# A change to a kernel

A Trainium2 kernel in raw Bass. Each change is traced through the code before it is run; then its result is given, and at the end why.

## The inputs

From the reference program:

~~~python
D_MODEL = 1024
BATCH = 1
SEQ = 1024
DEPTH = 1
DEC_BATCH = 8
DEC_SEQ = 8
PAST_LEN = 2048
PAGE_SIZE = 128
N_HEADS = 8
N_KV_HEADS = 2
REP = N_HEADS // N_KV_HEADS
HEAD_DIM = 64
ATTN_WIDTH = N_HEADS * HEAD_DIM
KV_WIDTH = N_KV_HEADS * HEAD_DIM
WINDOW = 128
ATTN_BLOCK = WINDOW
ROT_DIM = HEAD_DIM // 4
ROPE_THETA = 500000.0
NEG_INF = -1e30
SSM_WIDTH = D_MODEL - ATTN_WIDTH
SSM_GROUP = 16
N_SSM_GROUPS = SSM_WIDTH // SSM_GROUP
SSM_STATE = 64
IN_WIDTH = ATTN_WIDTH + 2 * KV_WIDTH + SSM_WIDTH
PEER_HEADS = 8
N_KEYS = 128
N_EXPERTS = N_KEYS * N_KEYS
PEER_TOPK = 16
PEER_QDIM = 256
PEER_HALF = PEER_QDIM // 2
PEER_CHUNK = 128
RMS_EPS = 1e-5
kernel_name = 'hymba_swa_s5_peer_step'
~~~

The reference program's inputs, by name, type and shape:

~~~text
x_prompt: float32 [1, 1024, 1024]
x_sample: float32 [8, 8, 1024]
cache_k: float32 [1, 8, 128, 2, 64]
cache_v: float32 [1, 8, 128, 2, 64]
state_ssm_re: float32 [1, 8, 32, 64]
state_ssm_im: float32 [1, 8, 32, 64]
norm_mix: float32 [1, 1024]
w_in: float32 [1, 1024, 1280]
b_in: float32 [1, 1280]
attn_sinks: float32 [1, 8]
ssm_lam_re: float32 [1, 32, 64]
ssm_lam_im: float32 [1, 32, 64]
ssm_log_step: float32 [1, 32]
ssm_b_re: float32 [1, 32, 64, 16]
ssm_b_im: float32 [1, 32, 64, 16]
ssm_c_re: float32 [1, 32, 16, 64]
ssm_c_im: float32 [1, 32, 16, 64]
ssm_d: float32 [1, 512]
ssm_w_glu: float32 [1, 512, 512]
ssm_b_glu: float32 [1, 512]
norm_attn_out: float32 [1, 512]
norm_ssm_out: float32 [1, 512]
w_out: float32 [1, 1024, 1024]
norm_ffn: float32 [1, 1024]
peer_w_query: float32 [1, 1024, 2048]
peer_sub_keys: float32 [1, 8, 2, 128, 128]
peer_u: float32 [1, 16384, 1024]
peer_v: float32 [1, 16384, 1024]
norm_final: float32 [1024]
~~~

## The kernel

This version passes the check below. Parts that the changes do not touch are left out, as marked.

~~~python
from contextlib import ExitStack
import concourse.bass as bass
import numpy as np
from concourse import mybir
F32 = mybir.dt.float32
U32 = mybir.dt.uint32
ALU = mybir.AluOpType
ACT = mybir.ActivationFunctionType
AX = mybir.AxisListType
P = 128
D = 1024
KD = D // P
SEQ, NB, DEC = 1024, 8, 8
NS_ROWS = NB * DEC
PT = SEQ // P
ROWS_PAD = (PT + 1) * P
assert 2 * NS_ROWS == P
PAST = 2048
HEADS, KV, REP, HD = 8, 2, 4, 64
# ... lines 20 to 32 left out
EH, KEYS, TOPK, QH = 8, 128, 16, 128
# ... lines 34 to 41 left out
class Count:
    def __init__(self, sem, step=1):
        self.sem, self.step = sem, step
        self.first = 2 if step == 1 else 1
    def prime(self, eng):
        assert self.step == 1
        eng.sem_inc(self.sem, 1)
    def mark(self, ins):
        ins.then_inc(self.sem, 16 if self.step >= 16 else 1)
    def of(self, eng, t):
        if isinstance(t, int) and t + self.first <= 0:
            return
        eng.wait_ge(self.sem, (t + self.first) * self.step)
    def held(self, eng, t):
        self.of(eng, t)
        eng.nop(nofuse=True)
class Steps:
    def __init__(self, sem):
        self.sem, self.n = sem, 0
    def mark(self, ins):
        self.n += 1
        ins.then_inc(self.sem, 1)
        return self.n
    def chain(self, eng, ins):
        self.mark(ins)
        eng.wait_ge(self.sem, self.n)
class Core:
    def __init__(self, nc, ctx, sems):
        self.nc, self.ctx, self.sems = nc, ctx, sems
    def sb(self, name, shape, dt=F32):
        return self.ctx.enter_context(self.nc.sbuf_tensor(name, shape, dt))
    def ps(self, name, shape):
        return self.ctx.enter_context(self.nc.psum_tensor(name, shape, F32))
    def sem(self, name):
        self.sems.append(self.nc.alloc_semaphore(name=name))
        return self.sems[-1]
    def count(self, name, step=1):
        return Count(self.sem(name), step)
    def steps(self, name):
        return Steps(self.sem(name))
def bcast(ap, n, dim):
    shape = list(ap.shape)
    return ap.unsqueeze(dim).to_broadcast(shape[:dim] + [n] + shape[dim:])
def mix_tokens(nc, sems, a, s, shared, par):
    with ExitStack() as ctx:
# ... lines 87 to 100 left out
        qT = c.sb("qT", [P, REP, P])
# ... lines 102 to 115 left out
        X = c.ps("X", [P, 512])
        QK = SC[:, 2:4, :, :].rearrange("p b c n -> p (b c n)")
        SCf = SC[:, :, :, :].rearrange("p b c n -> p (b c n)")
        weights, late = c.sem("weights_in"), c.sem("late_in")
        w_in_in = [c.sem(f"w_in_in{b}") for b in range(3)]
        kept = c.sem("kv_out")
        zeroed = c.sem("zeroed_a")
        x_in = [c.sem("x_in_even"), c.sem("x_in_odd")]
# ... lines 124 to 132 left out
        W_COLS = ((0, 512), (512, U_COL), (U_COL, IN_W))
        def x_is_in(eng, t, p):
            eng.wait_ge(x_in[p], (t - p + 2) * 8)
        def steps(eng, step):
# ... lines 137 to 141 left out
        with nc.Block() as block:
            @block.sync
            def _(sp):
# ... lines 145 to 174 left out
                sp.dma_start(ident[:], a["ident"]).then_inc(weights, 16)
                sp.dma_start(g_mix[:], a["g_mix"]).then_inc(weights, 16)
                sp.dma_start(half[:], a["minus_half"]).then_inc(weights, 16)
                sp.dma_start(b_in[:], a["b_in"].to_broadcast([P, IN_W])).then_inc(weights, 16)
                w_rows = a["w_in"].rearrange("(k p) n -> p k n", p=P)
                for b in (2, 0, 1):
                    lo, hi = W_COLS[b]
                    sp.dma_start(w_in[:, :, lo:hi], w_rows[:, :, lo:hi]).then_inc(w_in_in[b], 16)
# ... lines 183 to 185 left out
                sp.dma_start(sink[:], a["sink"].to_broadcast([P, HEADS])).then_inc(late, 16)
# ... lines 187 to 204 left out
            def _(pool):
# ... lines 206 to 242 left out
                pool.wait_ge(weights, 16 * N_W)
# ... lines 244 to 249 left out
            def _(act):
# ... lines 251 to 257 left out
                def step(t, p, first=False, last=False):
# ... lines 259 to 267 left out
                    for h in range(HEADS):
                        nc.scalar.activation(pr[:, h, :], sc[:, h, :], ACT.Exp, bias=nm[:, h:h + 1],
                                             accum_out=rs[:, h:h + 1])
# ... lines 271 to 283 left out
            def _(dve):
# ... lines 285 to 371 left out
                dve.wait_ge(weights, 16 * N_W)
# ... lines 373 to 383 left out
            def _(pe):
# ... lines 385 to 393 left out
                def project(t):
                    k["xT_done"].of(pe, t)
                    for b in (2, 0, 1):
                        lo, hi = W_COLS[b]
# ... lines 398 to 456 left out
                pe.wait_ge(weights, 16 * N_W)
# ... lines 458 to 464 left out
class Once:
    def __init__(self, core, phase):
        self.core, self.phase, self.sems = core, phase, {}
    def __getitem__(self, name):
        if name not in self.sems:
            self.sems[name] = self.core.sem(f"{self.phase}_{name}")
        return self.sems[name]
def mix_samples(nc, sems, a, s, shared):
    with ExitStack() as ctx:
# ... lines 474 to 480 left out
        qT = c.sb("qT_s", [P, NB, REP, DEC])
# ... lines 482 to 499 left out
        xr_in = c.sem("xr_in_s")
        vn_in, qkv_in, back_in, stores = c.sem("vn_in"), c.sem("qkv_in"), c.sem("back_in"), c.sem("stores_s")
# ... lines 502 to 508 left out
        with nc.Block() as block:
            @block.sync
            def _(sp):
# ... lines 512 to 514 left out
                for n, lo in (("k", AW), ("v", AW + KV * HD)):
                    out = a[f"new_{n}_sample"]
                    sp.dma_start(out[:, 0:W - DEC, :], a[f"cache_{n}"][:, DEC:W, :]).then_inc(stores, 16)
                    sp.dma_start(out[:, W - DEC:W, :], s["pj"][:, lo:lo + KV * HD].rearrange("(b i) n -> b i n", i=DEC)).then_inc(stores, 16)
# ... lines 519 to 522 left out
                for lo in (SEQ, SEQ + R):
                    sp.dma_start(s["x1"][lo:lo + R, :], xr[:]).then_inc(stores, 16)
                sp.wait_ge(stores, 16 * 6)
            @block.gpsimd
            def _(pool):
                pool.wait_ge(ev["ss"], 1)
                pool.tensor_scalar(ms, ss, 1.0 / AW, EPS, ALU.mult, ALU.add).then_inc(ev["ms"], 1)
# ... lines 530 to 532 left out
            def _(act):
                act.wait_ge(ev["q_turned"], 1)
                nc.scalar.activation(qT[:], TR[:, 0:REP * R].rearrange("p (r b i) -> p b r i", r=REP, i=DEC), ACT.Copy)
                nc.scalar.activation(kT[:, :, W:NK], TR[:, REP * R:5 * R].rearrange("p (b i) -> p b i", i=DEC),
                                     ACT.Copy).then_inc(ev["qT"], 1)
# ... lines 538 to 540 left out
                nc.scalar.activation(es, sd, ACT.Exp).then_inc(ev["probs"], 1)
                act.wait_ge(ev["p_turned"], 1)
                nc.scalar.activation(ptb[:].rearrange("p n m -> p (n m)"), KB[:, 0:4, :].rearrange("p n m -> p (n m)"),
                                     ACT.Copy).then_inc(ev["ptb"], 1)
                nc.scalar.activation(ptn[:].rearrange("p n m -> p (n m)"),
                                     KB[0:DEC, 4:8, :].rearrange("p n m -> p (n m)"), ACT.Copy).then_inc(ev["ptn"], 1)
                back(act, 1)
            @block.vector
            def _(dve):
# ... lines 550 to 565 left out
                nc.vector.tensor_tensor(den, rs, es, ALU.add).then_inc(ev["den"], 1)
                dve.wait_ge(ev["den"], 1)
                nc.vector.reciprocal(rden, den).then_inc(ev["rden"], 1)
                dve.wait_ge(ev["rden"], 1)
                dve.wait_ge(ev["weighed"], 1)
                nc.vector.tensor_tensor(oS[:], PO[:, 0, 0:4 * HD].rearrange("p (n d) -> p n d", d=HD),
                                        bcast(rden, HD, 2), ALU.mult).then_inc(ev["o_done"], 1)
                dve.wait_ge(xr_in, 16)
                dve.wait_ge(back_in, 16 * NB * KV)
                nc.vector.tensor_tensor_reduce(at2[:], at[:], at[:], 1.0, 0.0, ALU.mult, ALU.add, ss).then_inc(ev["ss"], 1)
# ... lines 576 to 587 left out
            def _(pe):
# ... lines 589 to 596 left out
                pe.wait_ge(ev["qT"], 1)
# ... lines 598 to 650 left out
class SsmParameters:
    def __init__(self, c):
# ... lines 653 to 665 left out
        self.loads = c.sem("loads_p")
# ... lines 667 to 675 left out
    def on_scalar(self, nc, act):
# ... lines 677 to 681 left out
        act.sem_inc(ev["dt"], 1)
        act.wait_ge(ev["angle"], 1)
        nc.scalar.activation(v["mag8"][:], v["lrdt"][:], ACT.Exp, scale=float(L))
        nc.scalar.activation(v["mag"][:], v["lrdt"][:], ACT.Exp).then_inc(ev["mag"], 1)
# ... lines 686 to 690 left out
    def on_vector(self, nc, dve):
# ... lines 692 to 696 left out
        def tell(eng, name):
            eng.sem_inc(ev[name], 1)
# ... lines 699 to 764 left out
class Shared:
    def __init__(self, c):
# ... lines 767 to 770 left out
        self.caches_in = c.sem("caches_in")
# ... lines 772 to 775 left out
def run_ssm(nc, sems, a, s, par):
    with ExitStack() as ctx:
# ... lines 778 to 798 left out
        loads, u_in, us_in, toe, stores = (c.sem(n) for n in ("loads_m", "u_in", "us_in", "toe_in", "stores_m"))
        copied = c.sem("bu_copied")
        y_copied = c.sem("y_copied")
        def tell(eng, name):
            eng.sem_inc(ev[name], 1)
        with nc.Block() as block:
            @block.sync
            def _(sp):
                sp.dma_start(ident[:], a["ident"]).then_inc(loads, 16)
                sp.dma_start(dsk[:].rearrange("p g c -> p (g c)"), a["d_skip"].to_broadcast([CH, SW])).then_inc(loads, 16)
# ... lines 809 to 846 left out
            def _(act):
                for b in range(8):
                    act.wait_ge(ev["wb_part"], b + 1)
                    nc.scalar.activation(WB[b // 4][:, 4 * (b % 4):4 * (b % 4) + 4, :],
                                         PA[:, b, :].rearrange("p (q n) -> p q n", n=P), ACT.Copy).then_inc(ev["wb"], 1)
                act.wait_ge(u_in, 16)
                nc.scalar.activation(U2g[:].rearrange("p (g j n) -> p j g n", j=L, n=CH),
                                     U2[:].rearrange("p (j g n) -> p j g n", j=L, n=CH), ACT.Copy).then_inc(ev["u_grouped"], 1)
# ... lines 855 to 861 left out
                for b in range(8):
                    act.wait_ge(ev["u_turned"], b + 1)
                    nc.scalar.activation(XT[:, 4 * b:4 * b + 4, 0:CK], PA[:, b, :].rearrange("p (g n) -> p g n", n=CK),
                                         ACT.Copy).then_inc(ev["xt"], 1)
                act.wait_ge(ev["us_turned"], 1)
                nc.scalar.activation(XT[:, :, CK:NC], PA[:, 0, 0:GRP * NB].rearrange("p (g n) -> p g n", n=NB),
                                     ACT.Copy).then_inc(ev["xt"], 1)
                for n in range(12):
# ... lines 870 to 872 left out
                    nc.scalar.activation(BU[x][:, q:q + w, :], PA[:, n % 8, 0:w * NC].rearrange("p (q n) -> p q n", n=NC),
                                         ACT.Copy).then_inc(copied, 1)
                act.wait_ge(toe, 16 * L)
                for b in range(8):
# ... lines 877 to 879 left out
                    nc.scalar.activation(out, PA[0:NB, b, :].rearrange("p (q j n) -> p q j n", q=4, j=L),
                                         ACT.Copy).then_inc(y_copied, 1)
                for b in range(8):
                    act.wait_ge(ev["y_part"], b + 1)
                    out = U2[:].rearrange("p (j q s n) -> p s q j n", j=L, q=PAIRS, s=2)[:, b // 4, 4 * (b % 4):4 * (b % 4) + 4]
                    nc.scalar.activation(out, PA[:, b, :].rearrange("p (q j n) -> p q j n", q=4, j=L),
                                         ACT.Copy).then_inc(y_copied, 1)
            @block.vector
            def _(dve):
# ... lines 889 to 899 left out
                tt(K16[:, :, 0:CH], K16[:, :, 0:CH], dd[:], ALU.add).then_inc(ev["k16"], 1)
# ... lines 901 to 988 left out
class PerTile:
    def __init__(self, sem, per):
        self.sem, self.n, self.base, self.per = sem, 0, 0, per
    def chain(self, eng, t, ins, nop=False):
        self.n += 1
        ins.then_inc(self.sem, 1)
# ... lines 995 to 1002 stand in the diff
def retrieve_experts(nc, sems, a, s):
    with ExitStack() as ctx:
        c = Core(nc, ctx, sems)
# ... lines 1006 to 1016 stand in the diff
        w_glu = glu_and_queries[:].rearrange("p (k n) -> p k n", n=SW)
        xnT = glu_and_queries[:, 0:KD * P].rearrange("p (k n) -> p k n", n=P)
        qT = glu_and_queries[:, KD * P:].rearrange("p (k n) -> p k n", n=P)
        b_glu = c.sb("b_glu", [P, SW])
        g_ffn = c.sb("g_ffn", [P, D])
        g_fin = c.sb("g_fin", [P, D])
# ... lines 1023 to 1025 left out
        place = c.sb("place", [P, NCAND])
        ring = c.sb("uv_ring", [P, RING, 2 * D])
# ... lines 1028 to 1030 left out
        xo = c.sb("xo", [P, D])
        S = c.sb("S", [P, EH, KEYS])
# ... lines 1033 to 1038 left out
        top_v = c.sb("top_v", [P, EH, 2, KS])
        top_i = c.sb("top_i", [P, EH, 2, KS], U32)
        top_f = c.sb("top_f", [P, EH, 2, KS])
        cand = yT_and_cand[:, 0:EH * NCAND].rearrange("p (h n) -> p h n", n=NCAND)
        cid = z_and_cid[:, 0:EH * NCAND].rearrange("p (h n) -> p h n", n=NCAND)
        best = c.sb("best", [P, EH, KS])
        pos = c.sb("pos", [P, EH, KS], U32)
        pos_f = c.sb("pos_f", [P, EH, KS])
        idx_f = c.sb("idx_f", [P, EH, KS])
        idx = c.sb("idx", [P, NSLOT], U32)
        ex = c.sb("ex", [P, EH, KS])
        gate = c.sb("gate", [P, NSLOT])
        dot = c.sb("dot", [P, NSLOT])
        act_w = c.sb("act_w", [P, NSLOT])
        wgt = c.sb("wgt", [P, NSLOT])
# ... lines 1054 to 1059 stand in the diff
        TQ = c.ps("TQ", [P, 2, 512])
# ... lines 1061 to 1067 stand in the diff
        k = {n: c.count(n) for n in (
            "y_gelu y_turned yT_done z_done zb_done gate_y sd_y_done yn_done yn_turned ynT_done bot_done xr_done "
# ... lines 1070 to 1075 stand in the diff
        gelus, wgts, diags = c.sem("gelus"), c.sem("weights_done"), c.sem("diags_done")
        dch = PerTile(c.sem("dve_steps_e"), DVE_STEPS)
        def row_is_in(eng, t, s_):
            eng.wait_ge(uv_in[s_ % RING], t * (16 * NSLOT // RING) + 16 * (s_ // RING + 1))
        def slots_of(turn):
            return NSLOT // 2 if turn == "samples" else NSLOT
# ... lines 1082 to 1091 stand in the diff
                def load_y(t):
                    k["yn_turned"].held(sp, t - 1)
                    y_in.mark(sp.dma_start(y[:], s["y_ssm"][bass.ts(t, P), :]))
                def load_glu(t):
                    k["s_b"].held(sp, t - 1)
                    glu_in.mark(sp.dma_start(w_glu[:], a["w_glu"].rearrange("(k p) n -> p k n", p=P)))
                def load_xr(t):
                    k["acc_begun"].held(sp, t - 1)
                    xr_in.mark(sp.dma_start(xr[:], s["x1"][bass.ts(t, P), :]))
                def out(t, n):
                    k["out_ready"].held(sp, t)
                    dst = a["y"][bass.ts(t, P), :] if n == P else a["y"][SEQ:SEQ + n, :]
                    sp.dma_start(dst, xo[0:n, :]).then_inc(stored, 16)
                    sp.wait_ge(stored, (t + 1) * 16)
                    sp.nop(nofuse=True)
                    sp.sem_inc(k["out_stored"].sem, 1)
                k["out_stored"].prime(sp)
                load_y(0)
                load_xr(0)
                sp.dma_start(ident[:], a["ident"]).then_inc(early, 16)
                load_glu(0)
                sp.dma_start(b_glu[:], a["b_glu"].to_broadcast([P, SW])).then_inc(early, 16)
# ... lines 1114 to 1124 stand in the diff
                    load_xr(t + 1)
                    load_y(t + 2)
                    load_glu(t + 2)
                    out(t, P)
                load_xr(PT)
                out(PT - 1, P)
                out(PT, NS_ROWS)
            @block.gpsimd
            def _(pool):
                def gather(t, s_):
                    pool.wait_ge(pv, t * NSLOT + s_ + 1)
                    pool.nop(nofuse=True)
                    pool.indirect_dma_start(
                        out=ring[:, s_ % RING, :], out_offset=None, in_=a["uv_table"],
# ... lines 1139 to 1150 stand in the diff
            @block.scalar
            def _(act):
                A = nc.scalar.activation
                def flat(x):
                    return x.rearrange("p b n -> p (b n)")
                def prepare(t, h, j):
                    at = (h, j)
                    if at == (0, 3):
                        y_in.of(act, t)
                        k["y_gelu"].mark(A(y[:], y[:], ACT.Gelu))
                    elif at == (0, 6):
                        k["y_turned"].of(act, t)
                        k["yT_done"].mark(A(flat(yT[:]), TQ[:, 0, :], ACT.Copy))
                    elif at == (0, 14):
                        k["zb_done"].of(act, t)
                        k["gate_y"].mark(A(z[:], z[:], ACT.Sigmoid))
                    elif at == (1, 6):
                        k["ms_y_done"].of(act, t)
                        k["sd_y_done"].mark(A(sd_y, ms_y, ACT.Sqrt))
                    elif at == (2, 9):
                        k["ms_x_done"].of(act, t)
                        k["sd_x_done"].mark(A(sd_x, ms_x, ACT.Sqrt))
                    elif at == (3, 2):
                        k["xn_turned"].of(act, t)
                        A(flat(xnT[:, 0:4, :]), TQ[:, 0, :], ACT.Copy)
                        k["xnT_done"].mark(A(flat(xnT[:, 4:8, :]), TQ[:, 1, :], ACT.Copy))
                    elif at in ((3, 8), (3, 12), (4, 4), (4, 8)):
                        n = "abcd"[((3, 8), (3, 12), (4, 4), (4, 8)).index(at)]
                        b = n in "bd"
                        k[f"q_{n}"].of(act, t)
                        k[f"qT_{n}"].mark(A(flat(qT[:, 4 * b:4 * b + 4, :]), TQ[:, int(b), :], ACT.Copy))
                    elif at in ((3, 15), (5, 0)):
                        n = "ab"[at == (5, 0)]
                        k[f"s_{n}"].of(act, t)
                        if n == "b":
                            k["topped_a"].of(act, t)
                        A(flat(S[:, 0:4, :]), ZS[:, 0, :], ACT.Copy)
                        k[f"S_{n}"].mark(A(flat(S[:, 4:8, :]), ZS[:, 1, :], ACT.Copy))
                    elif at == (6, 12):
                        k["nmax_done"].of(act, t)
# ... lines 1191 to 1196 stand in the diff
                        act.wait_ge(dots, t * NSLOT)
                    k["xn_taken"].mark(A(xn[:], xn_next[:], ACT.Copy))
                def activate(t, s_):
                    cols = slice(s_, s_ + BATCH)
# ... lines 1201 to 1207 stand in the diff
                    act.wait_ge(gelus, t * (NSLOT // BATCH) + s_ // BATCH + 1)
                    for n in range(s_, s_ + BATCH):
                        ins = A(wgt[:, n:n + 1], gate[:, n:n + 1], ACT.Copy, scale=act_w[:, n:n + 1])
                    ins.then_inc(wgts, 1)
                    act.wait_ge(wgts, t * (NSLOT // BATCH) + s_ // BATCH + 1)
                def diagonal(t, s_, diag):
                    act.wait_ge(pv, t * NSLOT + s_ + 1 + RING - DG)
                    A(dg[:, s_ % DG, :], diag[:], ACT.Copy, scale=wgt[:, s_:s_ + 1]).then_inc(diags, 1)
                def root_out(t, n):
                    k["ms_o_done"].of(act, t)
                    k["sd_o_done"].mark(A(sd_o[0:n], ms_o[0:n], ACT.Sqrt))
                def retrieve(turn, t):
                    diag = fold if turn == "samples" else ident
                    for b in range(BATCH, slots_of(turn), BATCH):
                        activate(t, b)
                        if b + BATCH == slots_of(turn) and turn != "samples":
                            take_rows(t + 1)
# ... lines 1225 to 1231 stand in the diff
                    root_out(t, NS_ROWS if turn == "samples" else P)
                def begin(t, diag):
                    activate(t, 0)
                    weigh(t, 0)
                    for s_ in range(BATCH):
                        diagonal(t, s_, diag)
                for n in ("y_gelu yT_done gate_y sd_y_done sd_x_done xnT_done qT_a qT_b qT_c qT_d S_a S_b ex_done "
# ... lines 1239 to 1252 stand in the diff
            @block.vector
            def _(dve):
                V = nc.vector
                turn_now = [None]
                def dch_(ins, nop=False):
                    dch.chain(dve, turn_now[0], ins, nop)
                def best16(vals, where, src):
                    dch_(V.max(vals[:, 0:8], src), True)
                    V.max_index(where[:, 0:8], vals[:, 0:8], src)
                    dch_(V.match_replace(src, vals[:, 0:8], src, LOWEST), True)
                    dch_(V.max(vals[:, 8:16], src), True)
                    dch_(V.max_index(where[:, 8:16], vals[:, 8:16], src), True)
                def pairwise(src, dst, op):
                    n = 0
                    for a0, a1, w in BLOCKS:
                        m = a1 - a0
                        x = bcast(src[:, :, 0, a0:a1], w, 3)
                        yy = bcast(src[:, :, 1, 0:w], m, 2)
                        ins = V.tensor_tensor(dst[:, :, n:n + m * w].rearrange("p h (m w) -> p h m w", w=w), x, yy, op)
                        n += m * w
                    return ins
                def prepare(t, h, j):
# ... lines 1275 to 1304 left out
                    elif h in (4, 5) and j % 2 == 1:
# ... lines 1306 to 1310 left out
                        if i == 7:
                            dve.sem_inc(k[f"topped_{n}"].sem, 1)
# ... lines 1313 to 1322 left out
                        k["nmax_done"].mark(V.tensor_scalar(nmax[:], best[:, :, 0:1].rearrange("p h o -> p (h o)"), -1.0, None, ALU.mult))
                        k["nmax_done"].of(dve, t)
                    elif at == (6, 14) or (h == 7 and j <= 12 and j % 2 == 0):
                        e = 0 if h == 6 else 1 + j // 2
                        dch_(V.tensor_tensor(match, bcast(place[:], KS, 1), bcast(pos_f[:, e, :], NCAND, 2), ALU.is_equal))
                        dch_(V.tensor_tensor(match, match, bcast(cid[:, e, :], KS, 1), ALU.mult))
                        dch_(V.tensor_reduce(idx_f[:, e, :], match, AX.X, ALU.add))
                    elif at == (7, 13):
                        k["ex_done"].of(dve, t)
                        dch_(V.reciprocal(esum[:], esum[:]))
                        if isinstance(t, int) and t == PT:
                            take(0, NS_ROWS, 0, 0, EH // 2)
                            gates, picks = take(NS_ROWS, P, 0, EH // 2, EH // 2)
                        else:
# ... lines 1337 to 1342 stand in the diff
                                            bcast(esum[lo:hi, h0:h0 + n], KS, 2), ALU.mult)
                    picks = V.tensor_copy(idx[lo:hi, cols].rearrange("p (h k) -> p h k", k=KS), idx_f[lo:hi, h0:h0 + n, :])
                    return gates, picks
                def take_rest(t):
                    gates, picks = take(0, P, EARLY // KS, EARLY // KS, EH - EARLY // KS)
                    k["gate_rest"].mark(gates)
                    k["idx_rest"].mark(picks)
                def product(t, s_):
                    if s_ == 0:
                        k["xn_taken"].held(dve, t)
                    row_is_in(dve, t, s_)
                    row = ring[:, s_ % RING, 0:D]
                    V.tensor_tensor_reduce(row, row, xn[:], 1.0, 0.0, ALU.mult, ALU.add, dot[:, s_:s_ + 1]).then_inc(dots, 1)
                def sum_out(t, n, used):
                    k["out_stored"].of(dve, t - 1)
                    dve.wait_ge(pv, used + RING)
                    k["acc_taken"].mark(V.tensor_copy(xo[0:n, :], acc[0:n, :]))
                    k["acc_taken"].of(dve, t)
                    k["ss_o_done"].mark(V.tensor_tensor_reduce(squares[0:n, :], xo[0:n, :], xo[0:n, :], 1.0, 0.0,
                                                               ALU.mult, ALU.add, ss_o[0:n]))
                    k["ss_o_done"].of(dve, t)
                    k["ms_o_done"].mark(V.tensor_scalar(ms_o[0:n], ss_o[0:n], 1.0 / D, EPS, ALU.mult, ALU.add))
                def norm_out(t, n):
                    k["sd_o_done"].of(dve, t)
                    dch_(V.reciprocal(rs_o[0:n], sd_o[0:n]))
# ... lines 1368 to 1379 stand in the diff
                        for s_ in range(LEAD - 1):
                            product(t + 1, s_)
                    sum_out(t, n, t * NSLOT + slots_of(turn))
                    if turn != "samples":
                        product(t + 1, LEAD - 1)
                    norm_out(t, n)
                for n in ("zb_done yn_done ynT_done xr_done xn_done topped_a topped_b idx_ready idx_rest nmax_done gate_ready gate_rest "
# ... lines 1387 to 1405 stand in the diff
                dch.turn_ends()
                retrieve("samples", PT)
            @block.tensor
            def _(pe):
                def prepare(t, h, j):
                    at = (h, j)
                    if at == (0, 4):
                        k["y_gelu"].of(pe, t)
                        k["xnT_done"].of(pe, t - 1)
                        for n in range(SW // P):
                            ins = nc.tensor.transpose(TQ[:, 0, n * P:(n + 1) * P], y[:, n * P:(n + 1) * P], ident[:])
# ... lines 1417 to 1438 left out
                    elif at == (2, 15):
                        k["xn_done"].of(pe, t)
                        for n in range(KD):
                            ins = nc.tensor.transpose(TQ[:, n // 4, (n % 4) * P:(n % 4 + 1) * P],
                                                      xn_next[:, n * P:(n + 1) * P], ident[:])
                        k["xn_turned"].mark(ins)
                    elif (h == 3 and 3 <= j < 11) or (h == 4 and j < 8):
                        i = j - 3 if h == 3 else j
                        if i == 0:
                            k["xnT_done"].of(pe, t)
                            k["qT_b"].of(pe, t if h == 4 else t - 1)
                            k["s_a"].of(pe, t if h == 4 else t - 1)
# ... lines 1451 to 1457 stand in the diff
                    elif at in ((3, 13), (4, 10)):
                        n = "ab"[h == 4]
                        k["qT_" + "bd"[h == 4]].of(pe, t)
                        if n == "b":
                            k["S_a"].of(pe, t)
                        for i in range(EH):
# ... lines 1464 to 1469 stand in the diff
                    for b in range(2):
                        ins = nc.tensor.matmul(ACC[:, b, :], ident[:], xr[:, 512 * b:512 * b + 512],
                                               start=True, stop=False)
                    k["acc_begun"].mark(ins)
                def add_v(t, s_, last):
                    pe.wait_ge(diags, t * NSLOT + s_ + 1)
                    for b in range(2):
                        ins = nc.tensor.matmul(ACC[:, b, :], dg[:, s_ % DG, :], ring[:, s_ % RING, D + 512 * b:D + 512 * b + 512],
                                               start=False, stop=last)
                    ins.then_inc(pv, 1)
                def retrieve(turn, t):
# ... lines 1481 to 1502 stand in the diff
def hybrid_layer(nc, a, s):
    sems = []
    def phase_ends():
        nc.clear_and_free_semaphores(sems)
# ... lines 1507 to 1518 left out
def host_layout(x):
# ... lines 1520 to 1523 left out
    pos = np.zeros(ROWS_PAD, np.float32)
    pos[:SEQ] = np.arange(SEQ)
    pos[SEQ:SEQ + NS_ROWS] = np.tile(PAST + np.arange(DEC), NB)
# ... lines 1527 to 1534 left out
        before = np.where((key > q) & (t > 0), 0, off)
# ... lines 1536 to 1542 left out
    out = {
# ... lines 1544 to 1549 left out
        "g_ssm": np.ascontiguousarray(f["norm_ssm_out"].reshape(SW // P, P).T),
        "g_ffn": f["norm_ffn"].reshape(1, D), "g_final": f["norm_final"].reshape(1, D),
        "sink": f["attn_sinks"].reshape(1, HEADS),
        "sink_s": np.ascontiguousarray(np.broadcast_to(
            f["attn_sinks"].reshape(KV, 1, REP, 1), (KV, 4, REP, DEC)).reshape(KV, P).T),
        "w_out": f["w_out"][0], "w_glu": f["ssm_w_glu"][0], "b_glu": f["ssm_b_glu"].reshape(1, SW),
        "cache_k": f["cache_k"].reshape(NB, W, KV * HD), "cache_v": f["cache_v"].reshape(NB, W, KV * HD),
        "h0_re": pairs(np.moveaxis(f["state_ssm_re"][0], 0, 2)), "h0_im": pairs(np.moveaxis(f["state_ssm_im"][0], 0, 2)),
        "lam_re": pairs(f["ssm_lam_re"][0]), "lam_im": pairs(f["ssm_lam_im"][0]),
        "log_step": pairs(np.broadcast_to(f["ssm_log_step"][0][:, None], (GRP, ST))),
# ... lines 1560 to 1566 stand in the diff
    }
    return {n: np.ascontiguousarray(v) for n, v in out.items()}
OUTPUTS = {
    "y": (SEQ + NS_ROWS, D), "new_k_prompt": (W, KV * HD), "new_v_prompt": (W, KV * HD),
    "ssm_re_prompt": (P, PAIRS), "ssm_im_prompt": (P, PAIRS),
# ... lines 1572 to 1574 left out
SCRATCH = {
    "u": (ROWS_PAD, SW), "x1": (ROWS_PAD, D), "pj": (NS_ROWS, U_COL),
# ... lines 1577 to 1603 left out
~~~

## The check

Each version is built for the chip and then run in the instruction-level simulator with its race detector on. The run must end, and the outputs must be finite and agree with the reference within bounds. A version can fail by a data race, a semaphore race, a deadlock, NaN or inf, wrong values, a read of memory that it has not written, or a refusal by the build. The simulator fills memory that was never written with NaN and refuses most reads of bytes that still belong to an earlier tile.

## Change 1, to the kernel above

~~~diff
--- before.py
+++ after.py
@@ -995,8 +995,8 @@
         eng.wait_ge(self.sem, self.n if t is None else self.base + t * self.per + self.n)
         if nop:
             eng.nop(nofuse=True)
-    def loop_begins(self):
-        self.base, self.n = self.n, 0
+    def loop_begins(self, t):
+        self.base, self.n = self.n - t * self.per, 0
     def turn_ends(self):
         assert self.n == self.per, (self.n, self.per)
         self.n = 0
@@ -1006,11 +1006,12 @@
         KS, NSLOT, RING, DG, BATCH, LEAD = TOPK, EH * TOPK, 8, 4, 2, 3
         EARLY = 6 * KS
         DVE_STEPS = 130
+        CATCH_UP = 40
         HC = 2 * EH
         BLOCKS = ((0, 2, 16), (2, 4, 5), (4, 8, 3), (8, 16, 1))
         NCAND = sum((a1 - a0) * b for a0, a1, b in BLOCKS)
         LOWEST = float(np.finfo(np.float32).min)
-        wq = c.sb("wq", [P, KD, EH * 2 * QH])
+        wq = c.sb("wq", [P, EH, KD, 2 * QH])
         keys = c.sb("keys", [QH, HC, KEYS])
         w_bot = c.sb("w_bot", [P, SW // P, D])
         glu_and_queries = c.sb("glu_and_queries", [P, 2 * KD * P])
@@ -1054,6 +1055,7 @@
         stat = c.sb("stat_e", [P, 16])
         nmax, esum = c.sb("nmax", [P, EH]), c.sb("esum", [P, EH])
         match = S[:].rearrange("p h n -> p (h n)")[:, 0:KS * NCAND].rearrange("p (k n) -> p k n", n=NCAND)
+        first_match = xo[:, 0:KS * NCAND].rearrange("p (k n) -> p k n", n=NCAND)
         squares = S[:].rearrange("p h n -> p (h n)")
         (ss_y, ms_y, sd_y, rs_y, ss_x, ms_x, sd_x, rs_x, ss_o, ms_o, sd_o, rs_o) = (stat[:, i:i + 1] for i in range(12))
         ACC = c.ps("ACC", [P, 2, 512])
@@ -1061,7 +1063,7 @@
         ZS = c.ps("ZS", [P, 2, 512])
         OP = c.ps("OP", [P, 2, 512])
         acc = ACC[:].rearrange("p b n -> p (b n)")
-        weights = c.sem("weights_e")
+        weights, keys_in = c.sem("weights_e"), c.sem("keys_in")
         early, bottom = c.sem("weights_e1"), c.sem("weights_e2")
         y_in, xr_in, glu_in = c.count("y_in", 16), c.count("xr_in", 16), c.count("glu_in", 16)
         stored = c.sem("stored_e")
@@ -1070,6 +1072,8 @@
             "sd_x_done xn_done xn_turned xnT_done q_a q_b q_c q_d qT_a qT_b qT_c qT_d s_a s_b S_a S_b topped_a topped_b "
             "idx_ready idx_rest nmax_done ex_done gate_ready gate_rest xn_taken acc_begun acc_taken "
             "ss_o_done ms_y_done ms_x_done ms_o_done sd_o_done out_ready out_stored").split()}
+        first = {n: c.sem(f"first_{n}") for n in "q qT s S topped nmax ex idx gate".split()}
+        wq_in = [c.sem(f"wq_in{e}") for e in range(EH)]
         uv_in = [c.sem(f"uv_in{i}") for i in range(RING)]
         dots = c.sem("dots_done")
         pv = c.sem("v_used")
@@ -1082,10 +1086,18 @@
         def prepared(turn, t, s_):
             h, j = divmod(s_, KS)
             if turn == "samples":
-                return None
+                return []
+            if turn == "first":
+                if s_ < CATCH_UP:
+                    return []
+                steps = NSLOT + KS
+                lo, hi = ((n - CATCH_UP) * steps // (NSLOT - CATCH_UP) for n in (s_, s_ + 1))
+                return [(1 + i // NSLOT, i % NSLOT // KS, i % KS) for i in range(lo, hi)]
             if h < EH - 1:
-                return t + 1, h + 1, j
-            return (t + 2, 0, j) if turn == "steady" else None
+                return [(t + 1, h + 1, j)]
+            return [(t + 2, 0, j)] if turn == "steady" else []
+        FIRST_HEADS = {2 * e - 1 + 3 * (e - 2) + 2 * i: (e, "BCD"[i]) for e in (2, 3) for i in range(3)}
+        FIRST_HEADS |= {13 + 7 * (e - 4) + 2 * i: (e, "ABCD"[i]) for e in range(4, EH) for i in range(4)}
         with nc.Block() as block:
             @block.sync
             def _(sp):
@@ -1114,11 +1126,13 @@
                 sp.dma_start(g_ssm[:], a["g_ssm"]).then_inc(early, 16)
                 sp.dma_start(w_bot[:], a["w_out"][AW:D, :].rearrange("(k p) n -> p k n", p=P)).then_inc(bottom, 16)
                 sp.dma_start(g_ffn[:], a["g_ffn"].to_broadcast([P, D])).then_inc(bottom, 16)
+                sp.dma_start(wq[:, 0].rearrange("p k n -> p (k n)"), a["w_query"][0]).then_inc(wq_in[0], 16)
+                sp.dma_start(keys[:].rearrange("d c n -> d (c n)"), a["keys"]).then_inc(keys_in, 16)
+                sp.dma_start(place[:], a["place"].to_broadcast([P, NCAND])).then_inc(keys_in, 16)
+                for e in range(1, EH):
+                    sp.dma_start(wq[:, e].rearrange("p k n -> p (k n)"), a["w_query"][e]).then_inc(wq_in[e], 16)
                 sp.dma_start(fold[:], a["fold"]).then_inc(weights, 16)
                 sp.dma_start(g_fin[:], a["g_final"].to_broadcast([P, D])).then_inc(weights, 16)
-                sp.dma_start(place[:], a["place"].to_broadcast([P, NCAND])).then_inc(weights, 16)
-                sp.dma_start(keys[:].rearrange("d c n -> d (c n)"), a["keys"]).then_inc(weights, 16)
-                sp.dma_start(wq[:], a["w_query"].rearrange("(k p) n -> p k n", p=P)).then_inc(weights, 16)
                 load_y(1)
                 load_glu(1)
                 with sp.Fori(0, PT - 1) as t:
@@ -1139,12 +1153,17 @@
                         in_offset=bass.IndirectOffsetOnAxis(ap=idx[:, s_:s_ + 1], axis=0)
                         ).then_inc(uv_in[s_ % RING], 16)
                 def retrieve(turn, t):
-                    k["idx_ready"].held(pool, t)
+                    if turn != "first":
+                        k["idx_ready"].held(pool, t)
                     for s_ in range(slots_of(turn)):
-                        if s_ == EARLY:
+                        if turn == "first" and s_ % KS == 0:
+                            pool.wait_ge(first["idx"], s_ // KS + 1)
+                            pool.nop(nofuse=True)
+                        elif turn != "first" and s_ == EARLY:
                             k["idx_rest"].held(pool, t)
                         gather(t, s_)
-                with pool.Fori(0, PT - 1) as t:
+                retrieve("first", 0)
+                with pool.Fori(1, PT - 1) as t:
                     retrieve("steady", t)
                 retrieve("eighth", PT - 1)
                 retrieve("samples", PT)
@@ -1191,6 +1210,20 @@
                         for e in range(EH):
                             ins = A(ex[:, e, :], best[:, e, :], ACT.Exp, bias=nmax[:, e:e + 1], accum_out=esum[:, e:e + 1])
                         k["ex_done"].mark(ins)
+                def first_queries(e):
+                    i, b = 2 * (e % 4), e % 2
+                    act.wait_ge(first["q"], e + 1)
+                    A(flat(qT[:, i:i + 2, :]), TQ[:, b, 0:2 * P], ACT.Copy).then_inc(first["qT"], 1)
+                def first_scores(e):
+                    i, b = 2 * (e % 4), e % 2
+                    act.wait_ge(first["s"], e + 1)
+                    if e >= 4:
+                        act.wait_ge(first["topped"], e - 3)
+                    A(flat(S[:, i:i + 2, :]), ZS[:, b, 0:2 * KEYS], ACT.Copy).then_inc(first["S"], 1)
+                def first_gates(e):
+                    act.wait_ge(first["nmax"], e + 1)
+                    A(ex[:, e, :], best[:, e, :], ACT.Exp, bias=nmax[:, e:e + 1],
+                      accum_out=esum[:, e:e + 1]).then_inc(first["ex"], 1)
                 def take_rows(t):
                     k["xn_done"].of(act, t)
                     if not isinstance(t, int) or t > 0:
@@ -1201,7 +1234,10 @@
                     act.wait_ge(dots, t * NSLOT + s_ + BATCH)
                     A(act_w[:, cols], dot[:, cols], ACT.Gelu).then_inc(gelus, 1)
                 def weigh(t, s_):
-                    if s_ == 0:
+                    if isinstance(t, int) and t == 0:
+                        if s_ % KS == 0:
+                            act.wait_ge(first["gate"], s_ // KS + 1)
+                    elif s_ == 0:
                         k["gate_ready"].of(act, t)
                     elif s_ == EARLY:
                         k["gate_rest"].of(act, t)
@@ -1225,7 +1261,9 @@
                         weigh(t, b)
                         for s_ in range(b, b + BATCH):
                             diagonal(t, s_, diag)
-                            if prep := prepared(turn, t, s_):
+                            if turn == "first" and FIRST_HEADS.get(s_, ("", ""))[1] == "B":
+                                first_gates(FIRST_HEADS[s_][0])
+                            for prep in prepared(turn, t, s_):
                                 prepare(*prep)
                     if turn != "samples":
                         begin(t + 1, fold if turn == "eighth" else ident)
@@ -1239,14 +1277,29 @@
                           "xn_taken sd_o_done").split():
                     k[n].prime(act)
                 act.wait_ge(early, 48)
-                for h in range(EH):
+                for h in range(3):
                     for j in range(KS):
                         prepare(0, h, j)
+                prepare(0, 3, 2)
+                first_queries(0)
+                first_scores(0)
+                first_queries(1)
                 take_rows(0)
-                for j in range(KS):
-                    prepare(1, 0, j)
+                first_scores(1)
+                first_queries(2)
+                first_scores(2)
+                first_gates(0)
+                for e in range(3, EH):
+                    first_queries(e)
+                    first_scores(e)
+                act.wait_ge(first["qT"], EH)
+                act.wait_ge(first["S"], EH)
+                for n in ("qT_a", "qT_b", "qT_c", "qT_d", "S_a", "S_b", "ex_done"):
+                    act.sem_inc(k[n].sem, 1)
                 begin(0, ident)
-                with act.Fori(0, PT - 1) as t:
+                first_gates(1)
+                retrieve("first", 0)
+                with act.Fori(1, PT - 1) as t:
                     retrieve("steady", t)
                 retrieve("eighth", PT - 1)
                 retrieve("samples", PT)
@@ -1337,6 +1390,35 @@
                             gates, picks = take(0, P, 0, 0, EARLY // KS)
                         k["gate_ready"].mark(gates)
                         k["idx_ready"].mark(picks)
+                def first_head(e, piece):
+                    head, i = slice(e, e + 1), 2 * (e % 4)
+                    if piece == "A":
+                        dve.wait_ge(first["S"], e + 1)
+                        dve.nop(nofuse=True)
+                        for n in range(2):
+                            best16(top_v[:, e, n, :], top_i[:, e, n, :], S[:, i + n, :])
+                        dve.sem_inc(first["topped"], 1)
+                    elif piece == "B":
+                        if e == 0:
+                            dve.wait_ge(keys_in, 16 * 2)
+                        dch_(V.tensor_copy(top_f[:, head], top_i[:, head]))
+                        dch_(V.tensor_scalar(top_f[:, head, 0, :], top_f[:, head, 0, :], float(KEYS), None, ALU.mult))
+                        pairwise(top_v[:, head], cand[:, head], ALU.add)
+                        dch_(pairwise(top_f[:, head], cid[:, head], ALU.add), True)
+                        best16(best[:, e, :], pos[:, e, :], cand[:, e, :])
+                        V.tensor_copy(pos_f[:, e, :], pos[:, e, :])
+                        dch_(V.tensor_scalar(nmax[:, head], best[:, e, 0:1], -1.0, None, ALU.mult))
+                        dve.sem_inc(first["nmax"], 1)
+                    elif piece == "C":
+                        dch_(V.tensor_tensor(first_match, bcast(place[:], KS, 1), bcast(pos_f[:, e, :], NCAND, 2), ALU.is_equal))
+                        dch_(V.tensor_tensor(first_match, first_match, bcast(cid[:, e, :], KS, 1), ALU.mult))
+                        dch_(V.tensor_reduce(idx_f[:, e, :], first_match, AX.X, ALU.add))
+                        V.tensor_copy(idx[:, KS * e:KS * (e + 1)], idx_f[:, e, :]).then_inc(first["idx"], 1)
+                    else:
+                        dve.wait_ge(first["ex"], e + 1)
+                        dch_(V.reciprocal(esum[:, head], esum[:, head]))
+                        V.tensor_tensor(gate[:, KS * e:KS * (e + 1)], ex[:, e, :],
+                                        esum[:, head].to_broadcast([P, KS]), ALU.mult).then_inc(first["gate"], 1)
                 def take(lo, hi, to, h0, n):
                     cols = slice(KS * to, KS * (to + n))
                     gates = V.tensor_tensor(gate[lo:hi, cols].rearrange("p (h k) -> p h k", k=KS), ex[lo:hi, h0:h0 + n, :],
@@ -1368,12 +1450,14 @@
                     k["out_ready"].mark(V.scalar_tensor_tensor(xo[0:n, :], xo[0:n, :], rs_o[0:n], g_fin[0:n, :],
                                                                ALU.mult, ALU.mult))
                 def retrieve(turn, t):
-                    turn_now[0] = t
+                    turn_now[0] = None if turn == "first" else t
                     for s_ in range(LEAD, slots_of(turn)):
                         product(t, s_)
-                        if s_ == KS - 4 and turn != "samples":
+                        if s_ == KS - 4 and turn in ("steady", "eighth"):
                             take_rest(t)
-                        if prep := prepared(turn, t, s_):
+                        if turn == "first" and s_ in FIRST_HEADS:
+                            first_head(*FIRST_HEADS[s_])
+                        for prep in prepared(turn, t, s_):
                             prepare(*prep)
                     n = NS_ROWS if turn == "samples" else P
                     if turn != "samples":
@@ -1387,19 +1471,27 @@
                           "acc_taken ss_o_done ms_y_done ms_x_done ms_o_done out_ready").split():
                     k[n].prime(dve)
                 dve.wait_ge(early, 48)
-                for h in range(EH):
+                for h in range(3):
                     for j in range(KS):
                         if (h, j) == (2, 0):
                             dve.wait_ge(bottom, 16 * 2)
-                        elif (h, j) == (3, 0):
-                            dve.wait_ge(weights, 16 * 5)
                         prepare(0, h, j)
-                for j in range(KS):
-                    if j < LEAD:
-                        product(0, j)
-                    prepare(1, 0, j)
-                dch.loop_begins()
-                with dve.Fori(0, PT - 1) as t:
+                for piece in "ABC":
+                    first_head(0, piece)
+                for e in range(1, 4):
+                    first_head(e, "A")
+                first_head(0, "D")
+                first_head(1, "B")
+                dve.wait_ge(weights, 16 * 2)
+                for s_ in range(LEAD):
+                    product(0, s_)
+                first_head(1, "C")
+                first_head(1, "D")
+                for n in ("topped_a", "topped_b", "nmax_done", "idx_ready", "gate_ready", "idx_rest", "gate_rest"):
+                    dve.sem_inc(k[n].sem, 1)
+                retrieve("first", 0)
+                dch.loop_begins(1)
+                with dve.Fori(1, PT - 1) as t:
                     retrieve("steady", t)
                 dch.turn_ends()
                 retrieve("eighth", PT - 1)
@@ -1451,7 +1543,7 @@
                         hc = i + 8 * (h == 4)
                         for n in range(KD):
                             ins = nc.tensor.matmul(TQ[:, i // 4, (i % 4) * P:(i % 4 + 1) * P],
-                                                   wq[:, n, hc * QH:(hc + 1) * QH], xnT[:, n, :],
+                                                   wq[:, hc // 2, n, hc % 2 * QH:(hc % 2 + 1) * QH], xnT[:, n, :],
                                                    start=(n == 0), stop=(n == KD - 1))
                         if i % 4 == 3:
                             k["q_" + "abcd"[2 * (h == 4) + i // 4]].mark(ins)
@@ -1464,6 +1556,25 @@
                             ins = nc.tensor.matmul(ZS[:, i // 4, (i % 4) * P:(i % 4 + 1) * P], qT[:, i, :],
                                                    keys[:, i + 8 * (h == 4), :], start=True, stop=True)
                         k[f"s_{n}"].mark(ins)
+                def first_queries(e):
+                    pe.wait_ge(wq_in[e], 16)
+                    if e >= 2:
+                        pe.wait_ge(first["qT"], e - 1)
+                    for i in range(2):
+                        for n in range(KD):
+                            ins = nc.tensor.matmul(TQ[:, e % 2, i * P:(i + 1) * P], wq[:, e, n, i * QH:(i + 1) * QH],
+                                                   xnT[:, n, :], start=(n == 0), stop=(n == KD - 1))
+                    ins.then_inc(first["q"], 1)
+                def first_scores(e):
+                    pe.wait_ge(first["qT"], e + 1)
+                    if e >= 2:
+                        pe.wait_ge(first["S"], e - 1)
+                    if e == 0:
+                        pe.wait_ge(keys_in, 16 * 2)
+                    for i in range(2):
+                        ins = nc.tensor.matmul(ZS[:, e % 2, i * KEYS:(i + 1) * KEYS], qT[:, 2 * (e % 4) + i, :],
+                                               keys[:, 2 * e + i, :], start=True, stop=True)
+                    ins.then_inc(first["s"], 1)
                 def begin(t):
                     k["xr_done"].of(pe, t)
                     k["acc_taken"].of(pe, t - 1)
@@ -1481,22 +1592,28 @@
                     begin(t)
                     for s_ in range(slots_of(turn)):
                         add_v(t, s_, s_ == slots_of(turn) - 1)
-                        if prep := prepared(turn, t, s_):
+                        for prep in prepared(turn, t, s_):
                             prepare(*prep)
                 for n in ("y_turned z_done yn_turned bot_done xn_turned q_a q_b q_c q_d s_a s_b acc_begun").split():
                     k[n].prime(pe)
                 pe.sem_inc(pv, RING)
                 pe.wait_ge(early, 48)
-                for h in range(EH):
+                for h in range(3):
                     for j in range(KS):
                         if (h, j) == (2, 0):
                             pe.wait_ge(bottom, 16 * 2)
-                        elif (h, j) == (3, 0):
-                            pe.wait_ge(weights, 16 * 5)
                         prepare(0, h, j)
-                for j in range(KS):
-                    prepare(1, 0, j)
-                with pe.Fori(0, PT - 1) as t:
+                k["xnT_done"].of(pe, 0)
+                first_queries(0)
+                for e in range(1, EH):
+                    first_queries(e)
+                    first_scores(e - 1)
+                first_scores(EH - 1)
+                pe.wait_ge(first["s"], EH)
+                for n in ("q_a", "q_b", "q_c", "q_d", "s_a", "s_b"):
+                    pe.sem_inc(k[n].sem, 1)
+                retrieve("first", 0)
+                with pe.Fori(1, PT - 1) as t:
                     retrieve("steady", t)
                 retrieve("eighth", PT - 1)
                 retrieve("samples", PT)
@@ -1560,7 +1677,7 @@
         "b_re": pairs(f["ssm_b_re"][0]), "b_im": pairs(f["ssm_b_im"][0]),
         "c_re": pairs(np.swapaxes(f["ssm_c_re"][0], 1, 2)), "c_im": pairs(np.swapaxes(f["ssm_c_im"][0], 1, 2)),
         "d_skip": f["ssm_d"].reshape(1, SW),
-        "w_query": f["peer_w_query"][0],
+        "w_query": f["peer_w_query"][0].reshape(KD, P, EH, 2 * QH).transpose(2, 1, 0, 3).reshape(EH, P, KD * 2 * QH),
         "keys": np.ascontiguousarray(np.transpose(f["peer_sub_keys"][0], (3, 0, 1, 2)).reshape(QH, EH * 2 * KEYS)),
         "place": np.arange(62, dtype=np.float32).reshape(1, 62),
         "uv_table": np.concatenate([f["peer_u"][0], f["peer_v"][0]], axis=1),
~~~

### Trace

1. Hunks in order:
- `loop_begins(t)`: chain base.
- `CATCH_UP = 40`; `wq` becomes `[P, EH, KD, 256]`.
- `first_match` aliases `xo`.
- `keys_in`, nine `first_*` and eight `wq_in` semaphores.
- `prepared` returns lists; `FIRST_HEADS` is a slot table.
- SP: one query DMA per head, `weights` drops to 2 DMAs.
- Pool, ACT, DVE and PE: tile 0 processed head by head, turn "first", loops from 1.
- `w_query` relaid on the host.

2. Layout. The host reshape gives (KD,P,EH,256), transposed to (EH,P,KD,256). `wq[:, e]` is [P,KD,256], and column hc*128 becomes head hc//2, offset hc%2*128. This agrees with the new matmul operand. `wq` keeps its size. NCAND = 32+10+12+8 = 62, so `first_match` needs 992 of 1024 columns of `xo`. Only DVE touches `xo` before the first `sum_out`.

3. Chain counts. In turn "first" `turn_now` is None, so waits are absolute. `loop_begins(1)` gives base = n0-130. At t=1 the wait is n0+n, and at t=7 it is n0+780+n after six loop turns. Both are exact.

4. Table. e=2: B,C,D at 3,5,7. e=3: 8,10,12. e=4..7 start A at 13,20,27,34, with B,C,D two slots apart, ending at 40. No slot collides. Each semaphore in `first` rises in head order.

5. Preamble, PE against ACT. PE issues q0,q1,s0,q2,s1 and so on. q(e) waits qT≥e-1, so the TQ bank e%2 has been copied. s(e) waits qT≥e+1 and S≥e-1, so its ZS bank is free. ACT runs q0,s0,q1,take_rows,s1,q2,s2,gates0,q3,s3. `first_queries(4)` overwrites `qT[:,0:2]` after q≥5; PE issued s0 before q4, and the Trainium skill's TensorE page says matmuls complete in program order. No cycle appears, and no bank is read while written.

6. Preamble, DVE. A0,B0,C0,A1,A2,A3 need S≥4. ACT reaches s3 after gates0, which needs nmax≥1 from B0. ACT's s4 to s7 need topped 1..4, given by A0..A3. D0 needs ex≥1: done. Products 0..2 need idx≥1 from C0. D1 needs ex≥2; ACT gives it after `begin(0)`, which needs dots≥2, gate≥1 and pv≥5 or 6 (primed with 8). This closes.

7. Do operands arrive in time? `place` and `keys` have `keys_in` 32, waited by DVE and PE. `g_fin` and `fold` have `weights` 32, waited by DVE before product 0; ACT's first use of `fold` follows many `dots` waits. PE waits every `wq_in[e]`. Covered.

8. Are the replaced counters right? Each skipped `k` name gets prime 1 plus one `sem_inc`, reaching 2, which is `of(0)`. The list q, qT, s, S, topped, nmax, ex, idx, gate and both rests is complete among printed names. `load_glu(1)` waits s_b≥2, which follows first_s≥8, so xnT and qT have been read.

9. `topped_a` says 2 while heads 4..7 of S are unread. Who can overwrite S? ACT's S_a for tile 1 is index 63, about slot 78; A7 is slot 34, and ACT's dots wait follows it. DVE's own uses are in order. The early increment is harmless.

10. First-turn slots. ACT at slot 3 waits nmax≥3; DVE posts it in B2 at slot 3, and activating batch 2 needs dots≥4, given by product 3. DVE D2 at slot 7 waits ex≥3: fine. For e=5, B at 22 and ACT batch 22 needs dots≥24; D at 26 comes after product 23. For e=7, batch 36 needs dots≥38 and D is at 40. Gathers 32,48,...,112 need C at 5,10,17,24,31,38: all earlier.

11. Buffers reused by tile 1's preparation. `cand`/`cid` were last read at 36 and 38; yT is index 6 at slot 44, with ACT having waited dots≥46. Index 125, (1,7,13), falls at slot 116 (124..125) and writes idx/gate columns 0..95. Product 116 implies pv≥117, hence 109 adds, so gathers and weights below 96 are finished. `take_rest(1)` comes at slot 12 of turn 1. Ordered.

12. Two preparations per slot. ACT at an even slot s first needs dots for s+1, and DVE makes product s+1 after its preparations at s. Can DVE at an even slot wait for ACT or PE in that same slot? That would deadlock. Slots start at m*18//11, m=s-40. Even-slot pairs include 6/7, 9/10, 16/17, 19/20, 22/23. S_b is index 80, alone at slot 89; its user (5,1)=81 is at slot 90. S_a 63 to first use 65 cannot share a slot. ex_done 108 to 125 is far. sd_x 41 shares odd slot 65 with 40. gate_y 14/15 is odd slot 49, and 142/143 odd slot 127.

13. One pair stays open: sd_y is ACT index 22, and 22/23 share even slot 54. If DVE reads it at (1,7) the run hangs; at (1,8) or later it does not. DVE preparation lines for heads 0 to 2 are left out, so this cannot be decided, nor can PE-to-DVE pairs such as z_done.

14. PE waiting for ACT in the same slot, as for xnT 50 then 51 at slot 71, is safe there: ACT needs product 71, whose gather needs add 63, and its diagonal needs add 67, while PE has issued add 71 before it waits. SP's `load_xr(1)` needs acc_begun(0), posted when PE enters the turn; `load_y(2)` and `load_glu(2)` follow the tile 1 marks.

15. Operands. Piece B uses one-head slices [P,1,m,w], D broadcasts [P,1] to [P,16], all in SBUF, and no PSUM operand is new on Pool. Eighteen semaphores are added; 256 exist on the core, but the total in use cannot be formed from the printed lines.

16. Weighing. No printed line shows a fault. The riskiest new access is the tile 0 reuse of S and of `cand`/`cid` under tile 1's preparation, closed for S and `cand` by `act.wait_ge(dots, t * NSLOT + s_ + BATCH)`. The remaining exposure is a hang at an even slot with two steps. The forecast is a pass.

Verdict before the run: it passes the check (chance of passing: 75 in 100).

### Result

The version passed the check. It also gave the right result on a Trainium2 chip.

## Why change 1 passed

A near version deadlocked:

~~~text
DeadlockException: Deadlock detected!
simulate(): machine quiescent with 16 timeline(s) still parked — deadlock:
  Core 0: DVE waits for an instruction of its own.
  The program has branches, so an instruction said to be still to come may never run.
  Core 0: DVE is stuck at I-9385 (CustomDveAnt, kernel.py:1335): dve_steps_e (Sem184) is 296 and must be >= 426. DVE I-9379 (TensorTensor, kernel.py:1334) adds 1 on each pass of its loop, and DVE is stuck in that loop at I-9385; 260 more instructions would add to it.
[cut]
~~~

From that version to this one:

~~~diff
--- before.py
+++ after.py
@@ -996,6 +996,6 @@
         if nop:
             eng.nop(nofuse=True)
-    def loop_begins(self):
-        self.base, self.n = self.n, 0
+    def loop_begins(self, t):
+        self.base, self.n = self.n - t * self.per, 0
     def turn_ends(self):
         assert self.n == self.per, (self.n, self.per)
@@ -1491,5 +1491,5 @@
                     dve.sem_inc(k[n].sem, 1)
                 retrieve("first", 0)
-                dch.loop_begins()
+                dch.loop_begins(1)
                 with dve.Fori(1, PT - 1) as t:
                     retrieve("steady", t)
~~~

It could most easily have broken in the absolute values of the DVE step semaphore. The first tile now runs before the loop, so `dve.Fori(1, PT - 1)` starts at t = 1. Inside the loop `chain` waits for `self.base + t * self.per + self.n`, with `per` = `DVE_STEPS` = 130. `self.base, self.n = self.n - t * self.per, 0`, called as `dch.loop_begins(1)`, subtracts one turn. With n0 steps counted before the loop, step n at t = 1 waits for n0 + n, exactly what DVE has posted by then.

The near version kept `self.base, self.n = self.n, 0` under the same loop. Its wait at t = 1 is n0 + 130 + n. The message shows this: `dve_steps_e` is 296 and must be at least 426, a gap of 130. The 260 more instructions that would add to it come behind the wait on DVE itself, so they never run. The stuck step is likely the first chained one of the loop.

In the original kernel the loop began at t = 0, where base = n0 was right. The rule comes from the code: the base must cancel the loop's first index times `per`. The message confirms it.

The trace in hindsight. The forecast was right. Step 3 decided the point that the near version breaks: base n0 - 130, wait n0 + n at t = 1, and n0 + 780 + n at t = 7 after six loop turns, all recounted as right. Step 16 named another place, the reuse of S and `cand`/`cid`, as riskiest.

Step 9 is false in one number: "about slot 78". Index 63 falls at m = 39, since 39*18//11 = 63, so slot 79; its conclusion stands.

Step 13 rested on left-out DVE lines for (1, 7). The pass settles that the 22/23 pair at slot 54 and the PE-to-DVE pairs do not hang. The build also settles step 15's open semaphore total.

To carry over. When a first trip is peeled off a loop whose semaphore waits are computed as base plus index times steps per turn, compute the first wait inside the loop with its new starting index and compare it with the count posted by then.
